# A change to a kernel

A Trainium2 kernel in Tile. Each change is traced through the code before it is run; then its result is given, and at the end why.

## The inputs

From the reference program:

~~~python
D_MODEL = 1024
BATCH = 1
SEQ = 512
DEPTH = 1
D_FF = 2816
MLSTM_HEADS = 4
MLSTM_DQK = 128
MLSTM_DV = 256
MLSTM_CHUNK = 64
CONV_WIDTH = 4
FOX_HEADS = 16
FOX_DH = 64
FOX_BLOCK = 128
N_MOD = 9
EPS = 1e-6
MLSTM_QK = MLSTM_HEADS * MLSTM_DQK
MLSTM_V = MLSTM_HEADS * MLSTM_DV
FOX_W = FOX_HEADS * FOX_DH
MIX_SPLITS = (MLSTM_QK, MLSTM_QK, MLSTM_V, MLSTM_V, MLSTM_HEADS, MLSTM_HEADS, FOX_W, FOX_W, FOX_W, FOX_HEADS, D_MODEL, D_MODEL)
MIX_WIDTH = 2 * MLSTM_QK + 2 * MLSTM_V + 2 * MLSTM_HEADS + 3 * FOX_W + FOX_HEADS + 2 * D_MODEL
kernel_name = "hybrid_mlstm_fox_macaron_adaln"
_drawn_inputs = setup_inputs
def setup_inputs(seed: int = 0) -> dict:
    key = jax.random.key(seed)
    ks = jax.random.split(key, 24)
    f32 = jnp.float32
    L = DEPTH
    D = D_MODEL
    def nrm(k, shape, scale):
        return jax.random.normal(k, shape, f32) * scale
    def gain(k, shape):
        return 1.0 + 0.05 * jax.random.normal(k, shape, f32)
    offs = _mix_offsets()
    b_mix = nrm(ks[9], (L, MIX_WIDTH), 0.02)
    b_mix = b_mix.at[:, offs[5]:offs[6]].add(jnp.linspace(3.0, 6.0, MLSTM_HEADS))
    b_mix = b_mix.at[:, offs[9]:offs[10]].add(jnp.linspace(2.0, 7.0, FOX_HEADS))
    return {
        "x": nrm(ks[0], (BATCH, SEQ, D), 1.0),
        "c": nrm(ks[1], (BATCH, D), 1.0),
        "w_ada": nrm(ks[2], (L, D, N_MOD * D), 0.5 * D ** -0.5),
        "b_ada": nrm(ks[3], (L, N_MOD * D), 0.02),
        "ffn1_norm_g": gain(ks[4], (L, D)),
        "ffn1_w_in": nrm(ks[5], (L, D, 2 * D_FF), D ** -0.5),
        "ffn1_w_out": nrm(ks[6], (L, D_FF, D), D_FF ** -0.5),
        "mix_norm_g": gain(ks[7], (L, D)),
        "w_mix": nrm(ks[8], (L, D, MIX_WIDTH), D ** -0.5),
        "b_mix": b_mix,
        "conv_w": nrm(ks[10], (L, CONV_WIDTH, 2 * MLSTM_QK), CONV_WIDTH ** -0.5),
        "conv_b": nrm(ks[11], (L, 2 * MLSTM_QK), 0.02),
        "mlstm_norm_g": gain(ks[12], (L, MLSTM_HEADS, MLSTM_DV)),
        "fox_q_norm_g": gain(ks[13], (L, FOX_HEADS, FOX_DH)),
        "fox_k_norm_g": gain(ks[14], (L, FOX_HEADS, FOX_DH)),
        "w_branch_a": nrm(ks[15], (L, MLSTM_V, D), MLSTM_V ** -0.5),
        "w_branch_b": nrm(ks[16], (L, FOX_W, D), FOX_W ** -0.5),
        "w_out": nrm(ks[17], (L, D, D), D ** -0.5),
        "ffn2_norm_g": gain(ks[18], (L, D)),
        "ffn2_w_in": nrm(ks[19], (L, D, 2 * D_FF), D ** -0.5),
        "ffn2_w_out": nrm(ks[20], (L, D_FF, D), D_FF ** -0.5),
    }
def setup_inputs(seed=0):
    import zlib
    import numpy as np
    out = dict(_drawn_inputs(seed))
    spreads = {}
    factors = {'b_ada': 3.69,
     'ffn1_norm_g': 7.629,
     'mix_norm_g': 8.0,
     'conv_b': 64.0,
     'mlstm_norm_g': 44.7,
     'fox_q_norm_g': 8.0,
     'fox_k_norm_g': 8.0,
     'ffn2_norm_g': 7.689,
     'conv_w': 3.448}
    for name, (base, spread) in spreads.items():
        noise = np.random.default_rng([zlib.crc32(name.encode()), seed]).standard_normal(out[name].shape)
        drawn = base * np.exp(spread * noise) if base else spread * noise
        out[name] = __import__('jax').numpy.asarray(drawn.astype(out[name].dtype))
    for name, factor in factors.items():
        out[name] = (out[name] * factor).astype(out[name].dtype)
    return out
~~~

## The kernel

This version passes the check below. Parts that the changes do not touch are left out, as marked.

~~~python
from contextlib import ExitStack
import concourse.bass as bass
from concourse import mybir
from concourse.masks import make_identity
F32 = mybir.dt.float32
F32R = mybir.dt.float32r
I32 = mybir.dt.int32
AF = mybir.ActivationFunctionType
ALU = mybir.AluOpType
AX = mybir.AxisListType
PSUM = bass.MemoryType.PSUM
DRAM = bass.MemoryType.DRAM
P = 128
T = 512
NT = 4
D = 1024
NK = 8
FF = 2816
NJ = 22
NJ0 = 3
EPS = 1e-6
BIG = 1e30
RSQ = (0.2740822732448578, 0.31394892930984497, 0.37500056624412537, 0.4999983012676239, 1.0)
QM, KM, VM, OM, IG, FG, QF, KF, VF, FFG, GA, GB = (
    0, 512, 1024, 2048, 3072, 3076, 3080, 4104, 5128, 6152, 6168, 7192)
R_N2, R_N3, R_CW, R_CB, R_QK, R_GG, R_MG, R_FQ, R_FK, R_OM = 0, 8, 16, 48, 56, 64, 80, 88, 96, 104
NROW = 112
W_OFF = (0, 512, 896, 1152)
P_OFF = (0, 128, 384, 768)
PT_OFF = (0, 768, 1152, 512)
MUL, ADD, SUB, MAX, MIN = ALU.mult, ALU.add, ALU.subtract, ALU.max, ALU.min
class Layer:
    def __init__(self, tc, es, A, out, dbg=None):
        self.tc, self.nc, self.es, self.A, self.out = tc, tc.nc, es, A, out
        self.dbg = dbg or {}
        pool = lambda name, **k: es.enter_context(tc.tile_pool(name=name, **k))
# ... lines 37 to 41 left out
        self.pg = pool("pg", bufs=4, space=PSUM)
# ... lines 43 to 45 left out
    def nm(self, s):
        self.n += 1
        return f"{s}_{self.n}"
    def tmp(self, pool, name):
        return pool.tile([P, 512], F32, name=self.nm(name), tag="t2", bufs=self.ntmp)
    def dump(self, name, ap):
        if name in self.dbg:
            self.nc.sync.dma_start(self.dbg[name], ap)
    def raw(self, shape, dmas):
        t = self.wp.tile(shape, F32, name=self.nm("raw"), tag="raw", bufs=3)
        for dst, src in dmas:
            self.nc.sync.dma_start(dst(t), src)
        return t
    def split(self, src, shape, eng=None, hi_v=False):
        nc = self.nc
        hi = self.wp.tile(shape, F32R, name=self.nm("wh"), tag="wh", bufs=4)
        lo = self.wp.tile(shape, F32R, name=self.nm("wl"), tag="wl", bufs=4)
        if hi_v:
            nc.vector.tensor_copy(hi, src)
        else:
            nc.scalar.activation(hi, src, AF.Copy)
        (eng or nc.vector).tensor_tensor(lo, src, hi, op=SUB)
        return hi, lo
    def w_stat(self, w, c0):
        sh = [P, NK, P]
        r = self.raw(sh, [(lambda t: t, w[:, c0:c0 + P].rearrange("(k p) n -> p k n", p=P))])
        return self.split(r, sh)
    def w_mov(self, w, r0, c0):
        sh = [P, 2, 512]
        r = self.raw(sh, [(lambda t: t, w[r0:r0 + 2 * P, c0:c0 + 512].rearrange("(k p) n -> p k n", p=P))])
        return self.split(r, sh)
    def mm3(self, ps, lh, ll, rh, rl, start, stop):
        mm = self.nc.tensor.matmul
        mm(ps, lh, rh, start=start, stop=False)
        mm(ps, lh, rl, start=False, stop=False)
        mm(ps, ll, rh, start=False, stop=stop)
    def gbank(self, shape=(P, 512)):
        return self.pg.tile(list(shape), F32, name=self.nm("g"), tag="g")
    def tbank(self, shape=(P, 512)):
        return self.pt.tile(list(shape), F32, name=self.nm("t"), tag="t")
    def rsqrt(self, v, n):
        nc, sp = self.nc, self.sp
        y = sp.tile([P, n], F32, name=self.nm("rq"), tag=f"rq{n}", bufs=4)
        t = sp.tile([P, n], F32, name=self.nm("rt"), tag=f"rt{n}", bufs=2)
        d = sp.tile([P, n], F32, name=self.nm("rd"), tag=f"rd{n}", bufs=2)
        V = nc.vector
# ... lines 92 to 102 left out
    def consts(self, tp):
# ... lines 104 to 106 left out
        self.rowsC = tp.tile([32, P], F32, name="rowsC")
        for r, ap in ((0, row(A["c"])), (8, row(A["ffn1_norm_g"])), (16, row(A["b_ada"][:, 0:2048]))):
            nc.scalar.dma_start(self.rowsC[r:r + ap.shape[0], :], ap)
        self.ident = cp.tile([P, P], F32, name="ident")
        make_identity(nc, self.ident)
        self.one = cp.tile([P, 1], F32, name="one")
        nc.gpsimd.memset(self.one, 1.0)
        self.rowsA = tp.tile([P, P], F32, name="rowsA")
# ... lines 115 to 125 left out
        self.gbias = cp.tile([96, 1], F32, name="gbias")
# ... lines 127 to 129 left out
        warm = tp.tile([P, 1], F32, name="warm")
        nc.scalar.activation(warm, self.one, AF.Silu)
        self.oneR = cp.tile([P, 1], F32R, name="oneR")
        nc.scalar.activation(self.oneR, self.one, AF.Copy)
        self.mod_d = self.dp.tile([9, D], F32, name="mod_d")
    def cols(self):
        nc, cp = self.nc, self.cp
        b = self.tbank()
        nc.tensor.transpose(b[:, 0:32], self.rowsC, self.ident[:32, :32])
        self.colC = cp.tile([P, 32], F32, name="colC")
        nc.vector.tensor_copy(self.colC, b[:, 0:32])
        nc.vector.scalar_tensor_tensor(self.colC[:, 24:32], self.colC[:, 24:32], 1.0, self.colC[:, 8:16], op0=ADD, op1=MUL)
        self.ccol = cp.tile([P, NK], F32, name="ccol")
        nc.scalar.activation(self.ccol, b[:, 0:NK], AF.Silu)
    def cols_rest(self):
        nc, cp = self.nc, self.cp
        b = self.tbank()
        nc.tensor.transpose(b[:, 0:NROW], self.rowsA[:NROW, :], self.ident[:NROW, :NROW])
        self.colA = cp.tile([P, NROW], F32, name="colA")
        nc.vector.tensor_copy(self.colA, b[:, 0:NROW])
    def x_tiles(self):
        self.x = [[self.xp.tile([P, 512], F32, name=self.nm("x"), tag=f"x{2 * tb + h}") for h in range(2)]
                  for tb in range(NT)]
    def x_load(self, src):
        for tb in range(NT):
            for h in range(2):
                self.nc.sync.dma_start(self.x[tb][h], src[tb * P:(tb + 1) * P, h * 512:(h + 1) * 512])
    def u_tiles(self):
        self.uh = [self.up.tile([P, T], F32R, name=self.nm("uh"), tag=f"uh{k}") for k in range(NK)]
        self.ul = [self.up.tile([P, T], F32R, name=self.nm("ul"), tag=f"ul{k}") for k in range(NK)]
    def x_sq(self, tb, h, junk):
        self.nc.scalar.activation(junk, self.x[tb][h], AF.Square, accum_out=self.ss[:, tb, h:h + 1])
    def xn_ffn(self, pool):
        t = pool.tile([P, 2, 512], F32, name=self.nm("xn"), tag="xn", bufs=2)
        return [t[:, h, :] for h in range(2)]
    def xn_start(self, pool):
        return [pool.tile([P, 512], F32, name=self.nm("xn"), tag="xs", bufs=8) for h in range(2)]
    def xn_branch(self, pool):
        return [pool.tile([P, 512], F32, name=self.nm("xn"), tag="yh", bufs=8) for h in range(2)]
    def ss_tile(self):
        self.ss = self.sp.tile([P, NT, 2], F32, name=self.nm("ss"), tag="ss", bufs=2)
    def xnorm(self, hf, pool):
        nc, sp = self.nc, self.sp
        v = sp.tile([P, 2], F32, name=self.nm("v"), tag="v", bufs=2)
# ... lines 174 to 184 left out
        return xn
    def u_from(self, ps, k, c0, w, G, sh, pool, start=False):
        nc = self.nc
        uf = self.tmp(pool, "uf")
        nc.scalar.activation(self.uh[k][:, c0:c0 + w], ps, AF.Identity, scale=G, bias=sh)
        if start:
            self.last_uf = nc.scalar.activation(uf[:, :w], ps, AF.Identity, scale=G, bias=sh)
        else:
            nc.vector.tensor_scalar(uf[:, :w], ps, G, sh, op0=MUL, op1=ADD)
        (nc.gpsimd if (k == 0 if start else k % 2) else nc.vector).tensor_tensor(
            self.ul[k][:, c0:c0 + w], uf[:, :w], self.uh[k][:, c0:c0 + w], op=SUB)
# ... lines 196 to 210 left out
    def gemm_stat(self, ps, w, c0, c1, ks=range(NK)):
        wh, wl = w
        for k in ks:
            self.mm3(ps[:wh.shape[2], c0:c1], wh[:, k, :], wl[:, k, :],
                     self.uh[k][:, c0:c1], self.ul[k][:, c0:c1], k == 0, k == NK - 1)
    def ada_row(self, v, pool, bank):
        nc, A = self.nc, self.A
        acc = pool.tile([P, D], F32, name=self.nm("acc"), tag="xn", bufs=2)
        br = pool.tile([1, D], F32, name=self.nm("br"), tag="xn", bufs=2)
# ... lines 220 to 236 left out
    def mod_cols(self, v, gain):
        nc, sp, cp = self.nc, self.sp, self.cp
        r = sp.tile([16, P], F32, name=self.nm("mr"), tag="mr", bufs=1)
        nc.sync.dma_start(r, self.mod_d[v:v + 2, :].rearrange("v (k p) -> (v k) p", p=P))
        b = self.tbank()
        nc.tensor.transpose(b[:, 0:16], r, self.ident[:16, :16])
        sh = cp.tile([P, NK], F32, name=f"sh{v}")
        G = cp.tile([P, NK], F32, name=f"G{v}")
        nc.vector.tensor_copy(sh, b[:, 0:NK])
        nc.vector.scalar_tensor_tensor(G, b[:, NK:2 * NK], 1.0, gain, op0=ADD, op1=MUL)
        return G, sh
    def mod_bcast(self, v, half, pool):
        t = pool.tile([P, 512], F32, name=self.nm("gb"), tag="gb", bufs=1)
        self.nc.sync.dma_start(t, self.mod_d[v:v + 1, half * 512:(half + 1) * 512].to_broadcast([P, 512]))
        return t
    def ffn_h(self, ps_a, ps_b, j, c0, c1, hp, tp):
        nc = self.nc
        w = c1 - c0
        s = self.tmp(tp, "sl")
        nc.scalar.activation(s[:, :w], ps_a[:, c0:c1], AF.Silu)
        nc.vector.tensor_tensor(s[:, :w], ps_b[:, c0:c1], s[:, :w], op=MUL)
        nc.scalar.activation(self.hh[j][:, c0:c1], s[:, :w], AF.Copy)
        nc.vector.tensor_tensor(self.hl[j][:, c0:c1], s[:, :w], self.hh[j][:, c0:c1], op=SUB)
    def h_tiles(self, hp):
        self.hh = [hp.tile([P, T], F32R, name=self.nm("hh"), tag=f"hh{j}", bufs=1) for j in range(NJ)]
        self.hl = [hp.tile([P, T], F32R, name=self.nm("hl"), tag=f"hl{j}", bufs=1) for j in range(NJ)]
    def ffn_in(self, w_in, j0, hp, tp, extra=None):
        for j in range(j0, NJ):
            pa, pb = self.gbank(), self.gbank()
            self.gemm_stat(pa, self.w_stat(w_in, j * P), 0, T)
            self.gemm_stat(pb, self.w_stat(w_in, FF + j * P), 0, T)
            self.ffn_h(pa, pb, j, 0, T, hp, tp)
            if extra:
                extra(j)
    def ffn_in_halves(self, w_in, nj, hp, tp):
        wa = [self.w_stat(w_in, j * P) for j in range(nj)]
        wb = [self.w_stat(w_in, FF + j * P) for j in range(nj)]
        pp = [(self.gbank(), self.gbank()) for _ in range(nj)]
        for h in range(2):
            for j in range(nj):
                c0, c1 = h * 256, (h + 1) * 256
                self.gemm_stat(pp[j][0], wa[j], c0, c1)
                self.gemm_stat(pp[j][1], wb[j], c0, c1)
                self.ffn_h(pp[j][0], pp[j][1], j, c0, c1, hp, tp)
    def token_gemm(self, lhs, nk, w, half, done, tail=2, extra=None, last=None):
        nch = nk // 2
        bank = self.tbank if half == 0 else self.gbank
        ps = [bank() for _ in range(NT)]
        def step(tb, ch, wc):
            for k2 in range(2):
                k = 2 * ch + k2
                lh, ll = lhs(k)
                self.mm3(ps[tb], lh[:, tb * P:(tb + 1) * P], ll[:, tb * P:(tb + 1) * P],
                         wc[0][:, k2, :], wc[1][:, k2, :], k == 0, k == nk - 1)
# ... lines 291 to 297 left out
        for tb in range(NT):
# ... lines 299 to 302 left out
            done(tb, half, ps[tb])
    def residual(self, factor, v, half, tp, final=False):
        nc = self.nc
        g = self.mod_bcast(v, half, tp)
        def done(tb, half, ps):
            s = slice(half * 512, (half + 1) * 512)
            t = self.tmp(tp, "rs")
            nc.vector.scalar_tensor_tensor(t, ps, factor, g, op0=MUL, op1=MUL)
            x = self.x[tb][half]
            nc.vector.tensor_tensor(x, x, t, op=ADD)
            if not final:
                self.x_sq(tb, half, t)
            else:
                nc.sync.dma_start(self.out[0, tb * P:(tb + 1) * P, s], x)
        return done
    def start(self, st, tp):
# ... lines 319 to 324 left out
        for tb in range(NT):
            for h in range(2):
                j = self.tmp(tp, "sq")
                if h:
                    self.x_sq(tb, h, j)
                else:
                    x = self.x[tb][h]
                    nc.vector.tensor_tensor_reduce(out=j, in0=x, in1=x, scale=1.0, scalar=0.0, op0=MUL, op1=ADD,
                                                   accum_out=self.ss[:, tb, 0:1])
        self.u_tiles()
        acc_ps = [self.gbank() for _ in range(4)] + [self.tbank() for _ in range(2)]
        cb = self.tbank()
        accs = {}
        bt = {}
        def turn(k, tbs):
            if k not in bt:
                bt[k] = self.tbank()
            for tb in tbs:
                nc.tensor.transpose(bt[k][:, tb * P:(tb + 1) * P], xn[tb][k // 4][:, k % 4 * P:(k % 4 + 1) * P], self.ident)
        def mod0():
            for v in range(2):
                r = st.tile([P, NK, P], F32, name=self.nm("ar"), tag="ar", bufs=15)
                nc.sync.dma_start(r, A["w_ada"][0][:, v * D:v * D + P].rearrange("(i p) n -> p i n", p=P))
                turn(0, (v,))
                turn(1, (v,))
                for i in range(NK):
                    nc.tensor.matmul(cb[:, 128 * (v + 1):128 * (v + 2)], r[:, i, :], self.ccol[:, i:i + 1].to_broadcast([P, P]), start=i == 0, stop=i == NK - 1)
        def mod(k):
            acc = [st.tile([P, 2, P], F32, name=self.nm("ac"), tag="ac", bufs=6) for _ in range(2)]
            for q in range(2):
                r = st.tile([P, 4, 2, P], F32, name=self.nm("ar"), tag="ar", bufs=15)
# ... lines 356 to 358 left out
                for i in range(4):
                    a, cc = acc[i % 2], self.ccol[:, 4 * q + i:4 * q + i + 1]
                    if q == 0 and i < 2:
                        nc.vector.tensor_scalar(a, r[:, i], cc, None, op0=MUL)
                    else:
                        nc.vector.scalar_tensor_tensor(a, r[:, i], cc, a, op0=MUL, op1=ADD)
            nc.vector.tensor_tensor(acc[0], acc[0], acc[1], op=ADD)
# ... lines 366 to 368 left out
        def load(k):
            raws[k] = self.raw(sh, [(lambda t, i=i: t[:, i, :],
                                     w_in[k * P:(k + 1) * P, i * FF:i * FF + NJ0 * P]) for i in range(2)])
        def prep(k):
            for v in range(2 if k else 0):
                nc.tensor.matmul(cb[:, 2 * k + v:2 * k + v + 1], accs[k][:, v, :], self.one, start=True, stop=True)
            m = sp.tile([P, 2], F32, name=self.nm("m"), tag="m", bufs=4)
            wr = raws.pop(k)
            if k:
                nc.vector.tensor_tensor(m[:, 0:1], cb[:, 2 * k:2 * k + 1], self.colC[:, 16 + k:17 + k], op=ADD)
                nc.vector.tensor_scalar(m[:, 1:2], cb[:, 2 * k + 1:2 * k + 2], self.colC[:, 8 + k:9 + k], self.colC[:, 24 + k:25 + k], op0=MUL, op1=ADD)
            else:
                nc.scalar.activation(m[:, 0:1], cb[:, 128:129], AF.Identity, bias=self.colC[:, 16:17])
                nc.scalar.activation(m[:, 1:2], cb[:, 256:257], AF.Identity, scale=self.colC[:, 8:9], bias=self.colC[:, 24:25])
            turn(k, range(NT) if k > 1 else (2, 3))
            if k:
                wh, wl = self.split(wr, sh, nc.gpsimd)
            self.u_from(bt[k], k, 0, T, m[:, 1:2], m[:, 0:1], tp, True)
            if not k:
                wh, wl = self.split(wr, sh, nc.gpsimd, True)
            return wh, wl
        xn = self.xnorm(0, st) + self.xnorm(1, st)
        for i in range(24):
            nc.tensor.transpose(cb[:, 128:256], self.ident, self.ident)
        mod0()
        load(0)
# ... lines 395 to 397 left out
        for k in range(NK):
# ... lines 399 to 404 left out
            if k < 3:
                todo.sort(key=lambda t: t[1])
            for n, (b, p) in enumerate(todo):
                s = slice(b // 2 * P, (b // 2 + 1) * P)
                mm = nc.tensor.matmul(acc_ps[b], (wl if p == 1 else wh)[:, b % 2, s], ul if p == 2 else uh,
                                      start=k == 0 and p == 0, stop=k == NK - 1 and p == 2)
                if n == 6 and k + 1 < NK:
                    with self.tc.issue_after(self.last_uf.ins), self.tc.issue_after(mm.ins):
                        nxt = prep(k + 1)
        self.cols_rest()
        return acc_ps
    def gates(self, mp, yp):
# ... lines 417 to 419 left out
        r = self.wp.tile(sh, F32, name="rawg", tag="raw", bufs=3)
# ... lines 421 to 423 left out
        ps = self.gbank()
        self.gemm_stat(ps, self.split(r, sh), 0, T)
        t = lambda n, p=96: mp.tile([p, T], F32, name=n, tag=n, bufs=1)
        zf, e, l, F = t("gz"), t("ge"), t("gl"), t("gF")
        nc.vector.tensor_scalar(zf, ps[:96, :], self.gbias, None, op0=ADD)
        nc.scalar.activation(e, zf, AF.Abs)
        nc.scalar.activation(e, e, AF.Exp, scale=-1.0)
        nc.scalar.activation(l, e, AF.Ln, bias=1.0)
        nc.vector.scalar_tensor_tensor(l, zf, 0.0, l, op0=MIN, op1=SUB)
        nc.gpsimd.memset(e, 0.0)
        nc.vector.tensor_tensor_scan(F, l, e, 0.0, op0=ADD, op1=ADD)
        fs, M, gm = t("gfs", 4), t("gM", 4), t("ggm", 64)
        nc.gpsimd.memset(gm, 0.0)
        nc.scalar.activation(fs, F[32:36, :], AF.Copy)
        nc.vector.tensor_tensor(gm[0:4, :], zf[0:4, :], fs, op=SUB)
        nc.vector.tensor_tensor_scan(M, gm[0:4, :], gm[0:4, :], 0.0, op0=MAX, op1=MAX)
        nc.vector.tensor_tensor(fs, fs, M, op=ADD)
        nc.scalar.activation(gm[32:36, :], fs, AF.Exp, scale=-1.0)
        b = self.tbank()
        for tb in range(NT):
            nc.tensor.transpose(b[:, tb * 64:(tb + 1) * 64], gm[:, tb * P:(tb + 1) * P], self.ident[:64, :64])
        self.gcol = yp.tile([P, NT, 64], F32, name="gcol")
        nc.vector.tensor_copy(self.gcol, b[:, 0:256].rearrange("p (b c) -> p b c", b=NT))
        af = t("gaf", 80)
        nc.scalar.activation(af[64:80, :], F[64:80, :], AF.Copy, scale=-8.0)
        self.M_d = self.dp.tile([4, T], F32, name="M_d")
        self.A_d = self.dp.tile([16, T], F32, name="A_d")
        nc.sync.dma_start(self.M_d, M)
        nc.sync.dma_start(self.A_d, af[64:80, :])
    def qk_conv(self, m, ps, ap, tp):
        nc, ca = self.nc, self.colA
        z = tp.tile([P, T + 4], F32, name=self.nm("cz"), tag="cz", bufs=2)
        y = tp.tile([P, T], F32, name=self.nm("cy"), tag="cy", bufs=2)
        nc.gpsimd.memset(z[:, 0:3], 0.0)
        nc.scalar.activation(z[:, 3:3 + T], ps, AF.Identity, bias=ca[:, R_QK + m:R_QK + m + 1])
        cw = lambda j: ca[:, R_CW + 8 * j + m:R_CW + 8 * j + m + 1]
        nc.vector.tensor_scalar(y, z[:, 0:T], cw(0), ca[:, R_CB + m:R_CB + m + 1], op0=MUL, op1=ADD)
        for j in range(1, 4):
            nc.vector.scalar_tensor_tensor(y, z[:, j:j + T], cw(j), y, op0=MUL, op1=ADD)
        nc.scalar.activation(y, y, AF.Silu)
        hi = ap.tile([P, T], F32R, name=self.nm("qkh"), tag="qk", bufs=16)
        lo = ap.tile([P, T], F32R, name=self.nm("qkl"), tag="qk", bufs=16)
        nc.scalar.activation(hi, y, AF.Copy)
        nc.vector.tensor_tensor(lo, y, hi, op=SUB)
        self.qk[m] = (hi, lo)
    def bias_bcast(self, pieces, ip):
        t = ip.tile([P, 512], F32, name=self.nm("bb"), tag="bb", bufs=1)
        c = 0
        for o, n in pieces:
            self.nc.sync.dma_start(t[:, c:c + n], self.A["b_mix"][0:1, o:o + n].to_broadcast([P, n]))
            c += n
        return t
    def u_gemm_tokens(self, chunks, width, done):
        ps = [self.gbank() for _ in range(NT)]
        for n, make in enumerate(chunks):
            wh, wl, k0, cnt = make()
            for tb in range(NT):
                s = slice(tb * P, (tb + 1) * P)
                for i in range(cnt):
                    k = k0 + i
                    self.mm3(ps[tb][:, :width], self.uh[k][:, s], self.ul[k][:, s], wh[:, i, :], wl[:, i, :],
                             k == 0, k == NK - 1)
                if n == len(chunks) - 1:
                    done(tb, ps[tb])
                if tb % 2:
                    yield
    def v_mlstm(self, half, ap, ip):
        nc, w = self.nc, self.A["w_mix"][0]
        bb = self.bias_bcast([(VM + half * 512, 512)], ip)
        vt = []
        for i in range(2):
            pair = [ap.tile([P, NT, 258], F32R, name=self.nm("vm"), tag="vm", bufs=6) for _ in range(2)]
            nc.scalar.activation(pair[0][:, :, 256:258], self.onz, AF.Copy)
            nc.scalar.activation(pair[1][:, :, 256:258], self.onz, AF.Copy, scale=0.0)
            vt.append(pair)
        def done(tb, ps):
            f = self.tmp(ip, "vf")
            nc.vector.tensor_tensor(f, ps, bb, op=ADD)
            for i in range(2):
                hi, lo = vt[i]
                s = slice(i * 256, (i + 1) * 256)
                nc.scalar.activation(hi[:, tb, 0:256], f[:, s], AF.Copy)
                nc.vector.tensor_tensor(lo[:, tb, 0:256], f[:, s], hi[:, tb, 0:256], op=SUB)
        def mk(ch):
            def make():
                wh, wl = self.w_mov(w, ch * 256, VM + half * 512)
                return wh, wl, 2 * ch, 2
            return make
        self.vt[2 * half:2 * half + 2] = vt
        yield from self.u_gemm_tokens([mk(c) for c in range(4)], 512, done)
    def mlstm_w(self, h, ip):
        nc, sp = self.nc, self.sp
        (qh, ql), (kh, kl) = self.qk[h], self.qk[4 + h]
        Mb = ip.tile([P, T], F32, name=self.nm("Mb"), tag="bc", bufs=4)
        nc.sync.dma_start(Mb, self.M_d[h:h + 1, :].to_broadcast([P, T]))
        Mm = ip.tile([P, T], F32, name=self.nm("Mm"), tag="bc", bufs=4)
        b4 = lambda t: t.rearrange("p (b t) -> p b t", b=NT)
        nc.gpsimd.tensor_tensor(b4(Mm), b4(Mb), self.maskM[:, None, :].to_broadcast([P, NT, P]), op=ADD)
        W = ip.tile([P, 1280], F32, name=self.nm("W"), tag="p6", bufs=5)
        Wh = ip.tile([P, 1280], F32R, name=self.nm("Wh"), tag="p6", bufs=5)
        Wl = ip.tile([P, 1280], F32R, name=self.nm("Wl"), tag="p6", bufs=5)
        for sb in range(NT):
            c0 = sb * P
            w = T - c0
            wd = max(w, 256)
            ps = self.tbank()
            s = slice(c0, c0 + P)
            self.mm3(ps[:, T - wd:], kh[:, s], kl[:, s], qh[:, T - wd:], ql[:, T - wd:], True, True)
            g = self.gcol[:, sb, h:h + 1]
            o = W_OFF[sb]
            nc.scalar.activation(W[:, o:o + P], Mm[:, s], AF.Exp, scale=-1.0, bias=g)
            if w > P:
                nc.scalar.activation(W[:, o + P:o + w], Mb[:, c0 + P:], AF.Exp, scale=-1.0, bias=g)
            ws = slice(o, o + w)
            nc.vector.scalar_tensor_tensor(W[:, ws], ps[:, c0:], float(P) ** -0.5, W[:, ws], op0=MUL, op1=MUL)
            nc.scalar.activation(Wh[:, ws], W[:, ws], AF.Copy)
            nc.vector.tensor_tensor(Wl[:, ws], W[:, ws], Wh[:, ws], op=SUB)
        self.W[h] = (Wh, Wl)
    def mlstm_h(self, h, ip):
        nc, sp = self.nc, self.sp
        (Wh, Wl), (vh, vl) = self.W[h], self.vt[h]
        ss = sp.tile([P, NT], F32, name=self.nm("hs"), tag="hs", bufs=2)
        hs = []
        for tb in range(NT):
            if tb % 2 == 0:
                h2 = ip.tile([P, 2, 256], F32, name=self.nm("hn"), tag="bc", bufs=4)
            ps = self.tbank()
            for sb in range(tb + 1):
                o = W_OFF[sb] + (tb - sb) * P
                self.mm3(ps[:, :258], Wh[:, o:o + P], Wl[:, o:o + P], vh[:, sb, :], vl[:, sb, :], sb == 0, sb == tb)
            d = sp.tile([P, 1], F32, name=self.nm("d"), tag="d", bufs=4)
            nc.vector.tensor_scalar(d, ps[:, 256:257], -1.0, self.gcol[:, tb, 32 + h:33 + h], op0=MUL, op1=MAX)
            nc.vector.tensor_tensor(d, d, ps[:, 256:257], op=MAX)
            nc.vector.reciprocal(d, d)
            hn = h2[:, tb % 2, :]
            nc.vector.tensor_scalar(hn, ps[:, 0:256], d, None, op0=MUL)
            j = ip.tile([P, 256], F32, name=self.nm("hj"), tag="t2", bufs=3)
            nc.scalar.activation(j, hn, AF.Square, accum_out=ss[:, tb:tb + 1])
            hs.append(hn)
        v = sp.tile([P, NT], F32, name=self.nm("hv"), tag="hv", bufs=2)
        nc.vector.tensor_scalar(v, ss, 1.0 / 256, EPS, op0=MUL, op1=ADD)
        r = self.rsqrt(v, NT)
        for tb in range(NT):
            nc.vector.tensor_scalar(hs[tb], hs[tb], r[:, tb:tb + 1], None, op0=MUL)
            nc.sync.dma_start(self.h_d[tb * P:(tb + 1) * P, h * 256:(h + 1) * 256], hs[tb])
    def fox_qkv(self, g, ip):
        nc, sp, w = self.nc, self.sp, self.A["w_mix"][0]
        o = g * 256
        bb = self.bias_bcast([(QF + o, 256), (KF + o, 256)], ip)
        tok = [ip.tile([P, 512], F32, name=self.nm("tk"), tag="tok", bufs=4) for _ in range(NT)]
        ss = sp.tile([P, NT, 8], F32, name=self.nm("fs"), tag="fs", bufs=2)
        def done(tb, ps):
            nc.vector.tensor_tensor(tok[tb], ps, bb, op=ADD)
            j = self.tmp(ip, "fj")
            nc.scalar.activation(j, tok[tb], AF.Square)
            nc.vector.tensor_reduce(ss[:, tb, :], j.rearrange("p (h d) -> p h d", h=8), AX.X, ADD)
        def mk(ch):
            def make():
                sh = [P, 2, 512]
                rows = w[ch * 256:(ch + 1) * 256]
                r = self.raw(sh, [(lambda t, i=i: t[:, :, i * 256:(i + 1) * 256],
                                   rows[:, c + o:c + o + 256].rearrange("(k p) n -> p k n", p=P))
                                  for i, c in enumerate((QF, KF))])
                wh, wl = self.split(r, sh)
                return wh, wl, 2 * ch, 2
            return make
        yield from self.u_gemm_tokens([mk(c) for c in range(4)], 512, done)
        v = sp.tile([P, NT * 8], F32, name=self.nm("fv"), tag="fv", bufs=2)
        nc.vector.tensor_scalar(v, ss.rearrange("p b h -> p (b h)"), 1.0 / 64, EPS, op0=MUL, op1=ADD)
        r = self.rsqrt(v, NT * 8)
        for tb in range(NT):
            t3 = tok[tb].rearrange("p (h d) -> p h d", h=8)
            nc.gpsimd.tensor_tensor(t3, t3, r[:, tb * 8:(tb + 1) * 8].unsqueeze(2).to_broadcast([P, 8, 64]), op=MUL)
        bv = self.bias_bcast([(VF + o, 256)], ip)
        vt = [ip.tile([P, NT, 2, P], F32R, name=self.nm("fvt"), tag="vm", bufs=6) for _ in range(2)]
        def donev(tb, ps):
            f = ip.tile([P, 256], F32, name=self.nm("vg"), tag="t2", bufs=3)
            nc.vector.tensor_tensor(f, ps[:, :256], bv[:, :256], op=ADD)
            for pr in range(2):
                f2 = f[:, pr * P:(pr + 1) * P].rearrange("p (h d) -> p h d", h=2)
                nc.scalar.activation(vt[pr][:, tb, :, 0:64], f2, AF.Copy)
                nc.gpsimd.tensor_tensor(vt[pr][:, tb, :, 64:P], f2, vt[pr][:, tb, :, 0:64], op=SUB)
        def mkv(ch):
            def make():
                sh = [P, 4, 256]
                r = self.raw(sh, [(lambda t: t, w[ch * 512:(ch + 1) * 512, VF + o:VF + o + 256]
                                   .rearrange("(k p) n -> p k n", p=P))])
                wh, wl = self.split(r, sh)
                return wh, wl, 4 * ch, 4
            return make
        self.fx[g] = (tok, vt)
        yield from self.u_gemm_tokens([mkv(c) for c in range(2)], 256, donev)
    def fox_t(self, g, ap):
        nc = self.nc
        tok, vt = self.fx[g]
        qk = []
        for pr in range(2):
            d = []
            for i, R in ((0, R_FQ), (1, R_FK)):
                c = i * 256 + pr * P
                b = self.tbank()
                for tb in range(NT):
                    nc.tensor.transpose(b[:, tb * P:(tb + 1) * P], tok[tb][:, c:c + P], self.ident)
                gc = self.colA[:, R + 2 * g + pr:R + 2 * g + pr + 1]
                hi = ap.tile([P, T], F32R, name=self.nm("fh"), tag="qk", bufs=16)
                lo = ap.tile([P, T], F32R, name=self.nm("fl"), tag="qk", bufs=16)
                nc.scalar.activation(hi, b, AF.Copy, scale=gc)
                nc.vector.scalar_tensor_tensor(lo, b, gc, hi, op0=MUL, op1=SUB)
                d.append((hi, lo))
            qk.append(d)
        self.fx[g] = (qk, vt)
    def fox_s(self, h, ip):
        nc, sp = self.nc, self.sp
        g, i = h // 4, h % 4
        pr, hb = i // 2, (i % 2) * 64
        (qh, ql), (kh, kl) = self.fx[g][0][pr]
        rows = slice(hb, hb + 64)
        A0 = ip.tile([P, T], F32, name=self.nm("A0"), tag="bc", bufs=4)
        nc.sync.dma_start(A0, self.A_d[h:h + 1, :].to_broadcast([P, T]))
        Am = ip.tile([P, T], F32, name=self.nm("Am"), tag="bc", bufs=4)
        b4 = lambda t: t.rearrange("p (b t) -> p b t", b=NT)
        nc.gpsimd.tensor_tensor(b4(Am), b4(A0), self.maskF[:, None, :].to_broadcast([P, NT, P]), op=ADD)
        S = ip.tile([P, 1280], F32, name=self.nm("S"), tag="p6", bufs=5)
        mn = sp.tile([P, NT, 2], F32, name=self.nm("mn"), tag="mn", bufs=4)
        sm = sp.tile([P, NT], F32, name=self.nm("sm"), tag="sm", bufs=4)
        for qb in range(NT):
            w = max(256, (qb + 1) * P)
            s = slice(qb * P, (qb + 1) * P)
            ps = self.tbank()
            self.mm3(ps[:, :w], qh[rows, s], ql[rows, s], kh[rows, :w], kl[rows, :w], True, True)
            o = P_OFF[qb]
            nc.vector.tensor_tensor_reduce(out=S[:, o + qb * P:o + (qb + 1) * P], in0=ps[:, s], in1=Am[:, s],
                                           scale=-0.125, scalar=3e38, op0=ADD, op1=MIN, accum_out=mn[:, qb, 0:1])
            m = mn[:, qb, 0:1]
            if qb:
                nc.vector.tensor_tensor_reduce(out=S[:, o:o + qb * P], in0=ps[:, :qb * P], in1=A0[:, :qb * P],
                                               scale=-0.125, scalar=m, op0=ADD, op1=MIN, accum_out=mn[:, qb, 1:2])
                m = mn[:, qb, 1:2]
            ws = slice(o, o + (qb + 1) * P)
            nc.scalar.activation(S[:, ws], S[:, ws], AF.Exp, scale=-1.0, bias=m, accum_out=sm[:, qb:qb + 1])
        self.S[h] = (S, sm)
    def fox_p(self, h, ip):
        nc = self.nc
        S, sm = self.S[h]
        nc.vector.reciprocal(sm, sm)
        for qb in range(NT):
            ws = slice(P_OFF[qb], P_OFF[qb] + (qb + 1) * P)
            nc.vector.tensor_scalar(S[:, ws], S[:, ws], sm[:, qb:qb + 1], None, op0=MUL)
        Ph = ip.tile([P, 1408], F32R, name=self.nm("Ph"), tag="p6", bufs=5)
        Pl = ip.tile([P, 1408], F32R, name=self.nm("Pl"), tag="p6", bufs=5)
        nc.scalar.activation(Ph[:, 512:640], self.ident, AF.Copy, scale=0.0)
        nc.scalar.activation(Pl[:, 512:640], self.ident, AF.Copy, scale=0.0)
        def evac(b, n, o):
            nc.scalar.activation(Ph[:, o:o + n], b[:, :n], AF.Copy)
            nc.vector.tensor_tensor(Pl[:, o:o + n], b[:, :n], Ph[:, o:o + n], op=SUB)
        tr = lambda b, c, qb, kb: nc.tensor.transpose(b[:, c:c + P], S[:, P_OFF[qb] + kb * P:P_OFF[qb] + (kb + 1) * P], self.ident)
        b = self.tbank()
        for qb in range(NT):
            tr(b, qb * P, qb, 0)
        evac(b, 512, 0)
        b = self.tbank()
        tr(b, 0, 3, 3)
        for qb in range(1, NT):
            tr(b, qb * P, qb, 1)
        evac(b, 512, 640)
        b = self.tbank()
        for qb in range(2, NT):
            tr(b, (qb - 2) * P, qb, 2)
        evac(b, 256, 1152)
        self.S[h] = (Ph, Pl)
    def fox_o(self, h, ip):
        nc = self.nc
        g, i = h // 4, h % 4
        pr, hb = i // 2, (i % 2) * 64
        rows = slice(hb, hb + 64)
        vt = self.fx[g][1]
        Ph, Pl = self.S[h]
        po = self.tbank()
        blk = ((0, 0, 0), (1, 768, P), (2, 1152, 256), (3, 512, 256))
        n = 0
        for kb, o, q0 in blk:
            for Px in (Ph, Pl):
                n += 1
                nc.tensor.matmul(po[:, q0:], vt[pr][:, kb, i % 2, :], Px[:, o:o + T - q0], start=n == 1, stop=n == 8)
        tmp = self.tmp(ip, "yt")
        ot = slice(64 - hb, 128 - hb)
        nc.scalar.activation(tmp[rows, :], po[ot, :], AF.Copy)
        nc.vector.tensor_tensor(self.yb[2 * g + pr][rows, :], po[rows, :], tmp[rows, :], op=ADD)
    def y_a(self, m, ap, ip):
        nc = self.nc
        ps = self.gbank()
        w = self.w_stat(self.A["w_mix"][0], OM + m * P)
        self.gemm_stat(ps, w, 0, T, range(0, 4))
        yield
        self.gemm_stat(ps, w, 0, T, range(4, 8))
        th = self.tmp(ip, "th")
        nc.scalar.activation(th, ps, AF.Tanh, scale=0.5, bias=self.hom[:, m:m + 1])
        nc.gpsimd.tensor_scalar(th, th, 0.5, 0.5, op0=MUL, op1=ADD)
        ht = ip.tile([P, NT, P], F32, name=self.nm("ht"), tag="tok", bufs=4)
        nc.sync.dma_start(ht, self.h_d[:, m * P:(m + 1) * P].rearrange("(b p) n -> p b n", p=P))
        b = self.tbank()
        for tb in range(NT):
            nc.tensor.transpose(b[:, tb * P:(tb + 1) * P], ht[:, tb, :], self.ident)
        ya = ap.tile([P, T], F32, name=self.nm("ya"), tag="qk", bufs=16)
        nc.vector.scalar_tensor_tensor(ya, b, self.colA[:, R_MG + m:R_MG + m + 1], th, op0=MUL, op1=MUL)
        self.ya[m] = ya
        yield
    def branch(self, m, i, bp, dst):
        nc, A = self.nc, self.A
        ps = self.gbank()
        self.gemm_stat(ps, self.w_stat(A["w_mix"][0], (GA, GB)[i] + m * P), 0, T)
        sg = bp.tile([P, T], F32, name=self.nm("sg"), tag="sg", bufs=2)
        nc.scalar.activation(sg, ps, AF.Sigmoid, bias=self.colA[:, R_GG + 8 * i + m:R_GG + 8 * i + m + 1])
        ps = self.gbank()
        wh, wl = self.w_stat(A[("w_branch_a", "w_branch_b")[i]][0], m * P)
        for k in range(NK):
            self.mm3(ps, wh[:, k, :], wl[:, k, :], self.y[k][0], self.y[k][1], k == 0, k == NK - 1)
        dst = sg if dst is None else dst
        nc.vector.tensor_tensor(dst, ps, sg, op=MUL)
        return dst
    def split_y(self, ys, bp):
        nc = self.nc
        self.y = []
        for y in ys:
            hi = bp.tile([P, T], F32R, name=self.nm("yh"), tag="yh", bufs=8)
            lo = bp.tile([P, T], F32R, name=self.nm("yl"), tag="yl", bufs=8)
            nc.scalar.activation(hi, y, AF.Copy)
            nc.vector.tensor_tensor(lo, y, hi, op=SUB)
            self.y.append((hi, lo))
    def run(self):
        nc, tc, A = self.nc, self.tc, self.A
        gain = lambda r: self.colA[:, r:r + NK]
        self.x_d = self.dp.tile([T, D], F32, name="x_d")
        self.h_d = self.dp.tile([T, D], F32, name="h_d")
        self.ntmp, self.xn_tiles = 5, self.xn_start
        with tc.tile_pool(name="f1t", bufs=1) as tp:
            self.consts(tp)
            with tc.tile_pool(name="st", bufs=1) as st:
                acc_ps = self.start(st, tp)
            self.xn_tiles = self.xn_ffn
            with tc.tile_pool(name="f1h", bufs=1) as hp:
# ... lines 765 to 768 left out
                def extra(j):
                    next(ada, None)
                    if j % 3:
                        next(ada, None)
                self.ffn_in(A["ffn1_w_in"][0], NJ0, hp, tp, extra)
                for _ in ada:
                    pass
                lhs = lambda k: (self.hh[k], self.hl[k])
                self.ss_tile()
                for half in range(2):
                    bank = self.tbank if half else self.gbank
                    ada = (s for v in (5 + 2 * half, 6 + 2 * half) for s in self.ada_row(v, tp, bank))
                    extra = lambda: (next(ada, None), next(ada, None))
                    self.token_gemm(lhs, NJ, A["ffn1_w_out"][0], half, self.residual(0.5, 2, half, tp), 2 + half, extra,
                                    (lambda: self.norm_half(0, tp, G2, sh2)) if half else None)
                    for _ in ada:
                        pass
# ... lines 786 to 791 left out
            for k in range(NK):
                self.dump(f"u2_{k}", self.uh[k].bitcast(F32))
        self.ntmp, self.xn_tiles = 3, None
        ys = ExitStack()
        yp = ys.enter_context(tc.tile_pool(name="y", bufs=1))
        self.ya = [None] * NK
        self.yb = [self.xp.tile([P, T], F32, name=f"yb{m}", tag=f"x{m}") for m in range(NK)]
        self.qk = [None] * 8
        w_mix = A["w_mix"][0]
        with tc.tile_pool(name="gates", bufs=1) as mp:
            ws = [self.w_stat(w_mix, m * P) for m in range(4)]
            pp = [self.gbank() for _ in range(4)]
            for h in range(2):
                for m in range(4):
                    self.gemm_stat(pp[m], ws[m], h * 256, (h + 1) * 256)
            for m in range(4):
                self.qk_conv(m, pp[m], yp, mp)
            self.gates(mp, yp)
            for m in range(4, 8):
                ps = self.gbank()
                self.gemm_stat(ps, self.w_stat(w_mix, m * P), 0, T)
                self.qk_conv(m, ps, yp, mp)
        with tc.tile_pool(name="att", bufs=1) as ip:
            self.maskM = ip.tile([P, P], F32, name="maskM")
            self.maskF = ip.tile([P, P], F32, name="maskF")
            for t, fill, sgn in ((self.maskM, BIG, 1), (self.maskF, -BIG, -1)):
                nc.gpsimd.memset(t, 0.0)
                nc.gpsimd.affine_select(t, t, pattern=[[sgn, P]], compare_op=ALU.is_ge, fill=fill,
                                        base=0, channel_multiplier=-sgn)
            self.onz = ip.tile([P, NT, 2], F32, name="onz")
            nc.gpsimd.memset(self.onz[:, :, 0:1], 1.0)
            nc.gpsimd.memset(self.onz[:, :, 1:2], 0.0)
            self.hom = ip.tile([P, NK], F32, name="hom")
            nc.vector.tensor_scalar(self.hom, self.colA[:, R_OM:R_OM + NK], 0.5, None, op0=MUL)
            self.vt, self.W, self.fx, self.S = [None] * 4, {}, {}, {}
            def advance(gen, n):
                for _ in range(n):
                    next(gen, None)
            advance(self.v_mlstm(0, ip, ip), 99)
            for h0, n, fill in ((0, 2, self.v_mlstm(1, ip, ip)), (2, 3, self.fox_qkv(0, ip))):
                for f, h in ((self.mlstm_w, h0), (self.mlstm_w, h0 + 1), (self.mlstm_h, h0), (self.mlstm_h, h0 + 1)):
                    f(h, ip)
                    advance(fill, n)
                advance(fill, 99)
            for n in range(18):
                if n % 4 == 0 and n < 16:
                    advance(fill, 99)
                    g = n // 4
                    self.fox_t(g, yp)
                    fill = self.fox_qkv(g + 1, ip) if g < 3 else (s for m in range(NK) for s in self.y_a(m, yp, ip))
                if 1 <= n < 17:
                    self.fox_p(n - 1, ip)
                    advance(fill, 1)
                if n >= 2:
                    self.fox_o(n - 2, ip)
                    advance(fill, 1)
                if n < 16:
                    self.fox_s(n, ip)
                    advance(fill, 1)
            advance(fill, 99)
            for m in range(NK):
                self.dump(f"ya_{m}", self.ya[m])
                self.dump(f"yb_{m}", self.yb[m])
        self.ntmp, self.xn_tiles = 4, self.xn_branch
        with tc.tile_pool(name="br", bufs=1) as bp:
            self.mh = [bp.tile([P, T], F32R, name=f"mh{m}") for m in range(NK)]
            self.ml = [bp.tile([P, T], F32R, name=f"ml{m}") for m in range(NK)]
            self.split_y(self.ya, bp)
            ta = []
            for m in range(NK):
                ta.append(self.branch(m, 0, bp, yp.tile([P, T], F32, name=self.nm("ta"), tag="qk", bufs=16)))
            self.split_y(self.yb, bp)
            for m in range(NK):
                t = self.branch(m, 1, bp, None)
                nc.gpsimd.tensor_tensor(t, t, ta[m], op=ADD)
                nc.scalar.activation(self.mh[m], t, AF.Copy)
                nc.vector.tensor_tensor(self.ml[m], t, self.mh[m], op=SUB)
            self.x_tiles()
            self.x_load(self.x_d)
            lhs = lambda k: (self.mh[k], self.ml[k])
            self.ss_tile()
            self.token_gemm(lhs, NK, A["w_out"][0], 0, self.residual(1.0, 5, 0, bp))
            G3, sh3 = self.mod_cols(6, gain(R_N3))
            self.token_gemm(lhs, NK, A["w_out"][0], 1, self.residual(1.0, 5, 1, bp), 3, None,
                            lambda: self.norm_half(0, bp, G3, sh3))
            self.norm_half(1, bp, G3, sh3)
        ys.close()
        self.ntmp = 5
        with tc.tile_pool(name="f2t", bufs=1) as tp, tc.tile_pool(name="f2h", bufs=1) as hp:
# ... lines 881 to 884 left out
            self.ffn_in(A["ffn2_w_in"][0], 2, hp, tp)
            lhs = lambda k: (self.hh[k], self.hl[k])
            self.token_gemm(lhs, NJ, A["ffn2_w_out"][0], 0, self.residual(0.5, 8, 0, tp, True))
            self.token_gemm(lhs, NJ, A["ffn2_w_out"][0], 1, self.residual(0.5, 8, 1, tp, True))
_INS = ["x", "c", "w_ada", "b_ada", "ffn1_norm_g", "ffn1_w_in", "ffn1_w_out", "mix_norm_g", "w_mix", "b_mix",
        "conv_w", "conv_b", "mlstm_norm_g", "fox_q_norm_g", "fox_k_norm_g", "w_branch_a", "w_branch_b", "w_out",
        "ffn2_norm_g", "ffn2_w_in", "ffn2_w_out"]
def hybrid_layer_kernel(tc, A, out, dbg=None):
    with ExitStack() as es:
        Layer(tc, es, A, out, dbg).run()
def kernel(**inputs):
# ... lines 896 to 898 left out
    from concourse.bass_utils import run_bass_kernel_spmd
    nc = bacc.Bacc("TRN2", target_bir_lowering=False, num_devices=1)
    arrays, A = {}, {}
    for name in _INS:
        a = np.ascontiguousarray(inputs[name])
        arrays[f"in_{name}_dram"] = a
        A[name] = nc.dram_tensor(f"in_{name}_dram", a.shape, mybir.dt.from_np(a.dtype), kind="ExternalInput").ap()
    out = nc.dram_tensor("out_0_dram", (1, T, D), F32, kind="ExternalOutput").ap()
# ... lines 907 to 911 left out
~~~

## The check

Each version is built for the chip and then run in the instruction-level simulator with its race detector on. The run must end, and the outputs must be finite and agree with the reference within bounds. A version can fail by a data race, a semaphore race, a deadlock, NaN or inf, wrong values, a read of memory that it has not written, or a refusal by the build. The simulator fills memory that was never written with NaN and refuses most reads of bytes that still belong to an earlier tile. Tile gives a tile its slot at its first write; tiles of one tag take their slots in the order in which the code first writes them, while other ready work may be reordered; a deadlock over slots is found when the kernel is built.

## Change 1, to the kernel above

~~~diff
--- before.py
+++ after.py
@@ -613,30 +613,33 @@
             return make
         self.fx[g] = (tok, vt)
         yield from self.u_gemm_tokens([mkv(c) for c in range(2)], 256, donev)
-    def fox_t(self, g, ap):
+    def fox_t(self, p, ap):
         nc = self.nc
+        g, pr = p // 2, p % 2
         tok, vt = self.fx[g]
-        qk = []
-        for pr in range(2):
-            d = []
-            for i, R in ((0, R_FQ), (1, R_FK)):
-                c = i * 256 + pr * P
-                b = self.tbank()
-                for tb in range(NT):
-                    nc.tensor.transpose(b[:, tb * P:(tb + 1) * P], tok[tb][:, c:c + P], self.ident)
-                gc = self.colA[:, R + 2 * g + pr:R + 2 * g + pr + 1]
-                hi = ap.tile([P, T], F32R, name=self.nm("fh"), tag="qk", bufs=16)
-                lo = ap.tile([P, T], F32R, name=self.nm("fl"), tag="qk", bufs=16)
-                nc.scalar.activation(hi, b, AF.Copy, scale=gc)
-                nc.vector.scalar_tensor_tensor(lo, b, gc, hi, op0=MUL, op1=SUB)
-                d.append((hi, lo))
-            qk.append(d)
-        self.fx[g] = (qk, vt)
+        lohi = (slice(0, 64), slice(64, P))
+        new = lambda n: ap.tile([P, T], F32R, name=self.nm(n), tag="qk", bufs=16)
+        q, k, kl = [new("fq") for _ in range(2)], [new("fk") for _ in range(2)], new("fl")
+        for i, R in ((0, R_FQ), (1, R_FK)):
+            c = i * 256 + pr * P
+            b = self.tbank()
+            for tb in range(NT):
+                nc.tensor.transpose(b[:, tb * P:(tb + 1) * P], tok[tb][:, c:c + P], self.ident)
+            gc = self.colA[:, R + p:R + p + 1]
+            for h in range(2):
+                own, oth = lohi[h], lohi[1 - h]
+                d = (q, k)[i][h]
+                nc.scalar.activation(d[own, :], b[own, :], AF.Copy, scale=gc[own, :])
+                lo = q[h][oth, :] if i == 0 else kl[own, :]
+                nc.vector.scalar_tensor_tensor(lo, b[own, :], gc[own, :], d[own, :], op0=MUL, op1=SUB)
+                if i:
+                    nc.scalar.activation(k[h][oth, :], b[own, :], AF.Copy, scale=gc[own, :])
+        self.qkt[p] = (q, k, kl)
     def fox_s(self, h, ip):
         nc, sp = self.nc, self.sp
-        g, i = h // 4, h % 4
-        pr, hb = i // 2, (i % 2) * 64
-        (qh, ql), (kh, kl) = self.fx[g][0][pr]
+        hb = h % 2 * 64
+        q, k, kl = self.qkt[h // 2]
+        q, k = q[h % 2], k[h % 2]
         rows = slice(hb, hb + 64)
         A0 = ip.tile([P, T], F32, name=self.nm("A0"), tag="bc", bufs=4)
         nc.sync.dma_start(A0, self.A_d[h:h + 1, :].to_broadcast([P, T]))
@@ -650,7 +653,8 @@
             w = max(256, (qb + 1) * P)
             s = slice(qb * P, (qb + 1) * P)
             ps = self.tbank()
-            self.mm3(ps[:, :w], qh[rows, s], ql[rows, s], kh[rows, :w], kl[rows, :w], True, True)
+            nc.tensor.matmul(ps[:, :w], q[:, s], k[:, :w], start=True, stop=False)
+            nc.tensor.matmul(ps[:, :w], q[rows, s], kl[rows, :w], start=False, stop=True)
             o = P_OFF[qb]
             nc.vector.tensor_tensor_reduce(out=S[:, o + qb * P:o + (qb + 1) * P], in0=ps[:, s], in1=Am[:, s],
                                            scale=-0.125, scalar=3e38, op0=ADD, op1=MIN, accum_out=mn[:, qb, 0:1])
@@ -823,7 +827,7 @@
             nc.gpsimd.memset(self.onz[:, :, 1:2], 0.0)
             self.hom = ip.tile([P, NK], F32, name="hom")
             nc.vector.tensor_scalar(self.hom, self.colA[:, R_OM:R_OM + NK], 0.5, None, op0=MUL)
-            self.vt, self.W, self.fx, self.S = [None] * 4, {}, {}, {}
+            self.vt, self.W, self.fx, self.qkt, self.S = [None] * 4, {}, {}, {}, {}
             def advance(gen, n):
                 for _ in range(n):
                     next(gen, None)
@@ -837,8 +841,9 @@
                 if n % 4 == 0 and n < 16:
                     advance(fill, 99)
                     g = n // 4
-                    self.fox_t(g, yp)
                     fill = self.fox_qkv(g + 1, ip) if g < 3 else (s for m in range(NK) for s in self.y_a(m, yp, ip))
+                if n % 2 == 0 and n < 16:
+                    self.fox_t(n // 2, yp)
                 if 1 <= n < 17:
                     self.fox_p(n - 1, ip)
                     advance(fill, 1)
~~~

### Trace

1. The diff, hunk by hunk.
- `fox_t` now takes a pair `p` (0..7), with `g, pr = p // 2, p % 2`. It makes five `"qk"` tiles (two `fq`, two `fk`, one `fl`; bufs=16) and uses two `tbank()` tiles. It reads `tok` of `self.fx[g]` and stores into `self.qkt[p]`; `self.fx[g]` is no longer replaced.
- `fox_s` reads `self.qkt[h // 2]`.
- The three matmuls of `mm3` become two: one of 128 rows, one of 64.
- `run` creates `self.qkt`.
- The loop sets `fill` first at n % 4 == 0, then calls `fox_t(n // 2, yp)` at every even n < 16. Half of each group's transposes thus move two trips later.

2. Arithmetic of the scores. For h=0, own=0:64 and oth=64:128. `d = (q, k)[i][h]` gets the high part in own rows. `q[h][oth, :]` gets the low part of q, and `k[h][oth, :]` gets the high part of k again. The full product is qh·kh + ql·kh. The second matmul adds qh·kl over `rows`. Those are the same three products as `mm3`. For h=1 the halves swap, and `hb = h % 2 * 64` matches. The gain column is `R + p`; the old one was `R + 2 * g + pr`, which equals it.

3. Written bytes. Is every half written before the 128-row matmul? q[0] gets own from the activation and oth from the vector op. k[0] gets own and oth from the two activations, and kl gets rows 0:64 at h=0 and 64:128 at h=1. Every row of the five tiles has a writer, and `fox_s(2p)` and `fox_s(2p+1)` come after `fox_t(p)` at n=2p. Closed.

4. Operands. `scalar_tensor_tensor(lo, b[own, :], gc[own, :], d[own, :])` has one tensor input in PSUM and one in SBUF, which respects the rule of the Trainium skill's PSUM page of at most one PSUM tensor input for VectorE. Its SBUF inputs `gc[own]` and `d[own]` start in the same quadrant. The output may sit 64 partitions away; `fox_o` already has such a shift in `tmp[rows, :], po[ot, :]`. The K=64 operands both start at `hb`, 0 or 64. Output width is at most 512 fp32, one bank; the first matmul has `start=True`, the second `stop=True`, on the same range. Legal as far as printed.

5. `"qk"` slots. The conv tiles number 8 × 2 = 16 and are last read in `mlstm_w`, before the loop. Each pair takes 5 and is released after `fox_s(2p+1)`. At n=14 pair 7 takes 5, pair 6 is finished after `fox_s(13)`, and three `ya` tiles have been coded by then. In the end 5 + 8 = 13 ≤ 16. The count alone gives no trouble.

6. `"tok"` slots for groups 0 to 2 (bufs=4, all four held by `tok` of group g). `fox_t(2g+1)` at n=4g+2 still reads all four. Can `fox_qkv(g+1)` write its new `tok` tiles before that point? `u_gemm_tokens` yields on odd tb, twice per chunk; `done` runs in the last chunk only, so the first write of a new `tok` comes in the 7th advance.
- g=0: n=0 gives 1 advance (only `fox_s`), n=1 gives 2; 3 before `fox_t(1)`.
- g=1: n=4 gives 3 and n=5 gives 3; 6 before `fox_t(3)`. The 7th follows `fox_p(5)` at n=6, after `fox_t(3)`.
- g=2: the same, 6 before `fox_t(5)` at n=10.
So the old `tok` tiles have all their reads coded before the new first write. The margin is exactly one advance, and it holds.

7. `"tok"` slots for group 3. At n=12, `fill` becomes the chain of `y_a`. `y_a` has its own tile there: `ht = ip.tile([P, NT, P], F32, name=self.nm("ht"), tag="tok", bufs=4)`, in the same pool `ip`. By hand:
- n=12: `fox_t(6)` reads columns for pr=0 of all four tiles.
- After `fox_p(11)`, advance 1 runs `y_a(0)` to its first yield.
- After `fox_o(10)`, advance 2 runs the rest: `nc.sync.dma_start(ht, ...)`, `b = self.tbank()`, four transposes of `ht` into `b`, then `ya`.
- After `fox_s(12)`, advance 3 starts `y_a(1)`.
- n=13: advances 4, 5, 6 complete `y_a(1)` and `y_a(2)`, two more `ht` tiles.
- n=14: only now `fox_t(7)` transposes `tok[tb][:, c:c + P]` with pr=1, for tb 0..3.
All four slots belong to `tok` of group 3, and each has a last reader in `fox_t(7)`. In the old loop both pairs were transposed at n=12 before any `y_a` step, so the slots were free.

8. Can `fox_t(7)` run ahead of the stalled `ht` load? Other ready work may be reordered, and `fox_t(7)` reads nothing that `y_a` writes. But its transposes are the first writes of a `tbank()` tile, tag `"t"`. `y_a(0)`'s `b` is an earlier tile of that tag, and tiles of one tag get their first writes in code order. `b` is first written by `nc.tensor.transpose(b[...], ht[:, tb, :], self.ident)`, which needs `ht` loaded. The chain is: `ht` needs a `"tok"` slot; the slot needs the transposes of `fox_t(7)`; those need their `"t"` tile first written after `b`; `b` needs `ht`. That is a cycle. It involves no timing and does not depend on the number of `tbank` buffers.

9. Does another release break the cycle? `self.fx[3]` keeps the same tiles, and release of a tile waits for all its accessors, `fox_t(7)` among them. `fox_s(12)` and `fox_s(13)`, coded after `y_a(0)`'s `b`, also take `tbank` tiles, so they stall behind `b` too. No fifth slot exists, as both uses say `bufs=4`. Nothing printed opens it.

10. Remaining places. `fox_o` takes `self.fx[g][1]`, still `vt`. `self.qkt` is set before the loop. Some of `run` is left out, but the attention loop is printed in full; the omitted lines of `__init__` do not affect the cycle.

11. Weighing. The arithmetic, operands and `"qk"` count hold, and groups 0 to 2 fit by one advance. The last group does not: `ht` asks for a `"tok"` slot before the final read of `tok` is coded, and the bank tag's order closes the cycle on every schedule. The forecast is a deadlock over slots, found when the kernel is built.

Verdict before the run: it deadlocks (chance of passing: 4 in 100).

### Result

The version deadlocked.

~~~text
DeadlockException: Deadlock detected!
Tile x_1570_8657 (needed by I-8665, InstDMACopy from kernel.py::156) is waiting for a slot of tag 'x0' of pool 'x' (bufs=1); all of that tag's slots are held by yb0_3212.
Tile x_1571_8658 (needed by I-8666, InstDMACopy from kernel.py::156) is waiting for a slot of tag 'x1' of pool 'x' (bufs=1); all of that tag's slots are held by yb1_3213.
Tile x_1572_8659 (needed by I-8667, InstDMACopy from kernel.py::156) is waiting for a slot of tag 'x2' of pool 'x' (bufs=1); all of that tag's slots are held by yb2_3214.
Tile x_1573_8660 (needed by I-8668, InstDMACopy from kernel.py::156) is waiting for a slot of tag 'x3' of pool 'x' (bufs=1); all of that tag's slots are held by yb3_3215.
Tile x_1574_8661 (needed by I-8669, InstDMACopy from kernel.py::156) is waiting for a slot of tag 'x4' of pool 'x' (bufs=1); all of that tag's slots are held by yb4_3216.
Tile ht_1254_6874 (needed by I-6875, InstDMACopy from kernel.py::727) is waiting for a slot of tag 'tok' of pool 'att' (bufs=4); all of that tag's slots are held by tk_1123_6190, tk_1124_6191, tk_1125_6192, tk_1126_6193.
Tile A0_1320_7177 (needed by I-7178, InstDMACopy from kernel.py::645) is waiting for a slot of tag 'bc' of pool 'att' (bufs=4); all of that tag's slots are held by A0_1257_6883, A0_1285_7015, Am_1258_6885, Am_1286_7017.
Tile x_1575_8662 (needed by I-8670, InstDMACopy from kernel.py::156) is waiting for a slot of tag 'x5' of pool 'x' (bufs=1); all of that tag's slots are held by yb5_3217.
Tile g_1366_7391 (needed by I-7398, InstMatmult from kernel.py::79) is waiting for a slot of tag 'g' of pool 'pg' (bufs=4); all of that tag's slots are held by g_1281_6996, g_1310_7122, g_1329_7207, g_1344_7290.
Tile wh_1415_7623 (needed by I-7625, InstActivation from kernel.py::66) is waiting for a slot of tag 'wh' of pool 'w' (bufs=4); all of that tag's slots are held by wh_1368_7394, wh_1380_7461, wh_1405_7557, wh_1410_7590.
[cut]
~~~

## Trying a fix

Steps 7 and 8 found it: `ht_1254_6874`, the first `ht` tile of `y_a`, waits for tag `tok` (bufs=4), held by `tk_1123_6190` to `tk_1126_6193`, whose last reader `fox_t(7)` is coded later. Transposing pair 7 before any `y_a` step supplies the release; the cut message's other waits are consistent with this stall.

~~~diff
--- before.py
+++ after.py
@@ -843,6 +843,8 @@
                     g = n // 4
                     fill = self.fox_qkv(g + 1, ip) if g < 3 else (s for m in range(NK) for s in self.y_a(m, yp, ip))
-                if n % 2 == 0 and n < 16:
+                if n % 2 == 0 and n < 14:
                     self.fox_t(n // 2, yp)
+                if n == 12:
+                    self.fox_t(7, yp)
                 if 1 <= n < 17:
                     self.fox_p(n - 1, ip)
~~~

All reads of group 3's `tok` tiles now precede the first `ht`, as before the change; groups 0 to 2 keep their spacing. Pairs 6 and 7 hold ten `qk` slots, and three `ya` tiles make 13 before pair 6 is finished; pair 5 has its last read at n=11. The remaining risk is an untested fault in the new operands, such as the 128-row and 64-row matmuls sharing one accumulation. Chance of passing: 88 in 100.

The patched version passed the check.

The run confirms that with `fox_t(7)` coded at n=12 no slot cycle is left and the check's other tests pass too; the patched version was not run on a chip. The patch cures the fault and gives up only the later transposes of pair 7. "three `ya` tiles make 13 before pair 6 is finished" is false: two, making 12, are coded before `fox_s(13)`, and the third follows it.

## Why change 1 failed

The deciding rule is the check's own: Tile writes the tiles of one tag first in code order, so a late reader that needs a tile of a second tag cannot pass an earlier tile of that tag. Before the change `fox_t` transposed both pairs of group 3 ahead of the first `y_a` step, so `ht` found the `"tok"` slots on their way to release.

On a chip. The build stops while the instructions are being ordered, so no program exists and nothing reaches a chip.

The trace in hindsight. The forecast was right. Steps 7 and 8 decided it, and they hold. The message confirms the `"tok"` wait; the `"t"` link appears in no printed line and is read from the code. The stuck A0 tiles fit step 9's claim that `fox_s(12)` and `fox_s(13)` stall.

Step 6 says "The margin is exactly one advance", and step 11 repeats that "groups 0 to 2 fit by one advance". For group 0 that is false: 3 advances precede `fox_t(1)`, and the first write of a new `tok` falls in the 7th. One advance is right for groups 1 and 2. Step 10's remark on the omitted `__init__` lines rests on unseen code. The patched version passed, which bears out the trace's finding that the arithmetic and operands hold in the check.

To carry over. When a change moves the last reads of a tile later in a software-pipelined loop, look for any other tile of the same tag first written in between, including in a generator's steps, and check whether the late reads need a tile of a second tag that is queued behind that writer's consumer.
